# A change to a kernel

A Trainium2 kernel in Tile. Each change is traced through the code before it is run; then its result is given, and at the end why.

## The inputs

From the reference program:

~~~python
D_MODEL = 1024
BATCH = 1
SEQ = 256
DEPTH = 1
EPS = 1e-6
NEG_INF = -1e30
FORCE_SCORE = 1e9
ROPE_THETA = 500000.0
Q_BLOCK = 128
A_HEADS = 8
A_KV_HEADS = 2
A_HEAD_DIM = 64
A_ROPE_DIM = A_HEAD_DIM // 4
CMP_LEN = 32
CMP_STRIDE = 16
CMP_HIDDEN = 256
SLC_LEN = 64
SLC_TOPK = 16
WINDOW = 512
A_WIDTH = A_HEADS * A_HEAD_DIM
A_KV_WIDTH = A_KV_HEADS * A_HEAD_DIM
B_HEADS = 8
Q_LORA = 256
KV_LORA = 128
B_NOPE = 64
B_ROPE = 32
B_V = 64
B_QK = B_NOPE + B_ROPE
B_WIDTH = B_HEADS * B_V
MIX_WIDTH = A_WIDTH + B_WIDTH
IN_SIZES = (A_WIDTH, A_KV_WIDTH, A_KV_WIDTH, A_KV_WIDTH, A_KV_WIDTH, A_KV_WIDTH, A_KV_WIDTH,
            3 * A_HEADS, Q_LORA, KV_LORA, B_ROPE)
IN_WIDTH = sum(IN_SIZES)
P_HEADS = 8
N_KEYS = 128
N_EXPERTS = N_KEYS * N_KEYS
P_KEY_DIM = 256
P_TOPK = 16
P_CHUNK = 128
kernel_name = 'hybrid_nsa_mla_peer_layer'
~~~

The reference program's inputs, by name, type and shape:

~~~text
x: float32 [1, 256, 1024]
positions: int32 [1, 256]
norm1_gain: float32 [1, 1024]
w_in: float32 [1, 1024, 1720]
nsa_q_gain: float32 [1, 64]
nsa_kc_gain: float32 [1, 64]
nsa_ks_gain: float32 [1, 64]
nsa_kw_gain: float32 [1, 64]
cmp_pos: float32 [1, 32, 64]
cmp_k_w1: float32 [1, 2048, 256]
cmp_k_w2: float32 [1, 256, 64]
cmp_v_w1: float32 [1, 2048, 256]
cmp_v_w2: float32 [1, 256, 64]
mla_q_lora_gain: float32 [1, 256]
mla_w_uq: float32 [1, 256, 768]
mla_kv_lora_gain: float32 [1, 128]
mla_w_ukv: float32 [1, 128, 1024]
mla_q_gain: float32 [1, 96]
mla_k_gain: float32 [1, 96]
out_gain_a: float32 [1, 512]
out_gain_b: float32 [1, 512]
w_out: float32 [1, 1024, 1024]
norm2_gain: float32 [1, 1024]
peer_w_q: float32 [1, 1024, 2048]
peer_sub_keys: float32 [1, 8, 2, 128, 128]
peer_u: float32 [1, 16384, 1024]
peer_v: float32 [1, 16384, 1024]
~~~

## The kernel

This version passes the check below. Parts that the changes do not touch are left out, as marked.

~~~python
import numpy as np
import concourse.bacc as _bacc
import concourse.bass as bass
import concourse.tile as tile
from concourse import mybir
from concourse.bass_utils import run_bass_kernel_spmd
F32 = mybir.dt.float32
F32R = mybir.dt.float32r
F16 = mybir.dt.float16
BF16 = mybir.dt.bfloat16
I32 = mybir.dt.int32
U32 = mybir.dt.uint32
AF = mybir.ActivationFunctionType
ALU = mybir.AluOpType
AX = mybir.AxisListType
PSUM = bass.MemoryType.PSUM
EPS = 1e-6
NEG = -1e30
LOWEST = -3e38
ROPE_THETA = 500000.0
GSCALE = 32768.0
MAGIC = 12582912.0
TWO_PI = 6.283185307179586
PI_DOWN = 3.1415925025939941
C_ID = 0
C_SEL = 128
C_BLK = 256
C_CMN = 264
C_CM1 = 296
C_INV = 328
C_IOTA = 344
C_TRI = 472
C_I16 = 600
C_ONE = 616
C_N = 617
P_G1 = 0
P_G2 = 8
P_OG = 16
P_QL = 24
P_KVL = 26
P_POS = 27
P_N = 43
R_Q = 0
R_KS = 64
R_KW = 128
R_KC = 192
R_BQ = 256
R_BK = 352
R_N = 448
WIN_GROUPS = (256, 184, 256, 256, 256, 256, 256)
def _constants():
    c = np.zeros((128, C_N), np.float32)
    p = np.arange(128)
    c[:, C_ID:C_ID + 128] = np.eye(128)
    for r in range(4):
        for g in range(2):
            for n in range(15):
                c[g * 32 + n, C_SEL + r * 32 + g * 16 + n] = 1.0
    for m in range(8):
        c[m * 16:(m + 1) * 16, C_BLK + m] = 1.0
    for tt in range(2):
        t = tt * 128 + p
        for n in range(16):
            ok = (16 * n + 31 <= t) if n < 15 else np.zeros(128, bool)
            c[:, C_CMN + tt * 16 + n] = np.where(ok, 0.0, NEG if n < 15 else LOWEST)
            c[:, C_CM1 + tt * 16 + n] = ok
    c[:, C_INV:C_INV + 16] = (ROPE_THETA ** (-np.arange(0, 32, 2) / 32)).astype(np.float32)
    c[:, C_IOTA:C_IOTA + 128] = np.arange(128)
    c[:, C_TRI:C_TRI + 128] = np.where(np.arange(128)[None, :] <= p[:, None], 0.0, NEG)
    c[:, C_I16:C_I16 + 16] = np.arange(16)
    c[:, C_ONE] = 1.0
    return c
def body(tc, nc, ap, dbg=None):
    V, A, T, G, S = nc.vector, nc.scalar, nc.tensor, nc.gpsimd, nc.sync
    def tap(name, src):
        if dbg and name in dbg:
            S.dma_start(out=ap["dbg_" + name], in_=src)
    from contextlib import ExitStack
    with ExitStack() as ctx:
        pool = lambda name, bufs, **k: ctx.enter_context(tc.tile_pool(name=name, bufs=bufs, **k))
        cst = pool("cst", 1)
        big = pool("big", 1)
        rawp = pool("raw", 3)
        ring = pool("ring", 2)
        sm = pool("sm", 2)
        ps = pool("ps", 6, space=PSUM)
        acc = pool("acc", 2, space=PSUM)
        def slot(i, name, dt=F32):
            return big.tile([128, 4096], dt, tag="b%d" % i, name=name)
        class Ring:
            def __init__(self, ap, size, n):
                self.ap, self.size, self.n, self.i = ap, size, n, 0
            def __call__(self, w=None):
                o = (self.i % self.n) * self.size
                self.i += 1
                return self.ap[:, o:o + (w or self.size)]
        def bank(name):
            return ps.tile([128, 512], F32, tag="ps", name=name)
        def raw(name):
            return rawp.tile([128, 2048], F32, tag="raw", name=name)
        def small(shape, name, dt=F32, bufs=None):
            return sm.tile(shape, dt, tag=name, name=name, bufs=bufs or 2)
        def mm3(out, ahi, alo, bhi, blo, start, stop):
            T.matmul(out, lhsT=ahi, rhs=bhi, start=start, stop=False)
            T.matmul(out, lhsT=ahi, rhs=blo, start=False, stop=False)
            T.matmul(out, lhsT=alo, rhs=bhi, start=False, stop=stop)
        def rsqrt(out, ss, n, p=128, m=1):
            x = small([128, 16], "rs_x")[:p, :m]
            y = small([128, 16], "rs_y")[:p, :m]
            t = small([128, 16], "rs_t")[:p, :m]
            V.tensor_scalar(x, ss, 1.0 / n, EPS, op0=ALU.mult, op1=ALU.add)
            V.tensor_scalar(y.bitcast(U32), x.bitcast(U32), 1, None, op0=ALU.logical_shift_right)
            V.tensor_scalar(y.bitcast(I32), y.bitcast(I32), -1.0, float(0x5F3759DF), op0=ALU.mult, op1=ALU.add)
            V.tensor_scalar(x, x, -0.5, None, op0=ALU.mult)
            for i in range(3):
                o = out if i == 2 else y
                V.tensor_tensor(t, y, y, op=ALU.mult)
                V.tensor_tensor(t, t, x, op=ALU.mult)
                V.scalar_tensor_tensor(o, t, 1.5, y, op0=ALU.add, op1=ALU.mult)
# ... lines 120 to 129 left out
        for tt in range(2):
            S.dma_start(out=x[:, tt, :], in_=ap["x"][tt * 128:(tt + 1) * 128, :])
        con = cst.tile([128, C_N], F32, name="con")
        A.dma_start(out=con, in_=ap["con"])
        pp = cst.tile([128, P_N], F32, name="pp")
        A.dma_start(out=pp, in_=ap["pp"])
        ident = con[:, C_ID:C_ID + 128]
        one = con[:, C_ONE:C_ONE + 1]
        posi = cst.tile([128, 3], I32, name="posi")
        G.memset(posi, 0)
        for tt in range(2):
            A.dma_start(out=posi[:, tt:tt + 1], in_=bass.AP(tensor=ap["pos"].tensor, offset=tt * 128, ap=[[1, 128], [1, 1]]))
        for g in range(2):
            A.dma_start(out=posi[g * 32:g * 32 + 15, 2:3], in_=bass.AP(tensor=ap["pos"].tensor, offset=31, ap=[[16, 15], [1, 1]]))
        offs = np.cumsum([0] + [8 * g for g in WIN_GROUPS])
        def split_pack(src, i, w, name):
            r = raw(name)[:, :8 * w]
            S.dma_start(out=r, in_=src)
            d = slot(i, name + "s", F32R)
            hi, lo = d[:, :8 * w], d[:, 2048:2048 + 8 * w]
            A.activation(out=hi, in_=r, func=AF.Copy)
            V.tensor_tensor(lo, r, hi.bitcast(F32), op=ALU.subtract)
            return (hi.rearrange("p (k n) -> p k n", k=8), lo.rearrange("p (k n) -> p k n", k=8))
        def win_pack(gi, i):
            return split_pack(ap["win"][:, offs[gi]:offs[gi + 1]], i, WIN_GROUPS[gi], "win%d" % gi)
        def transposed_split(src, gain_col, dst):
            for tt in range(2):
                for kk in range(2):
                    b = bank("tx")
                    for k in range(4):
                        c = kk * 4 + k
                        T.transpose(b[:, k * 128:(k + 1) * 128], src[:, tt, c * 128:(c + 1) * 128], ident)
                    f = r_tsf().rearrange("p (k n) -> p k n", k=4)
                    V.tensor_tensor(f, b.rearrange("p (k n) -> p k n", k=4),
                                    pp[:, gain_col + kk * 4:gain_col + kk * 4 + 4, None].broadcast_to((128, 4, 128)), op=ALU.mult)
                    h = dst[:, kk * 4:kk * 4 + 4, 0, tt * 128:(tt + 1) * 128]
                    A.activation(out=h, in_=f, func=AF.Copy)
                    V.tensor_tensor(dst[:, kk * 4:kk * 4 + 4, 1, tt * 128:(tt + 1) * 128], f, h.bitcast(F32), op=ALU.subtract)
        def norm_rows(src, name):
            ss = small([128, 2], name + "_ss")
            rs = small([128, 2], name + "_rs")
            xs = xs1.rearrange("p (t d) -> p t d", t=2)
            for tt in range(2):
                A.activation(out=xs[:, tt, :], in_=src[:, tt, :], func=AF.Square, accum_out=ss[:, tt:tt + 1])
            rsqrt(rs, ss, 1024.0, 128, 2)
            for tt in range(2):
                V.tensor_scalar(xs[:, tt, :], src[:, tt, :], rs[:, tt:tt + 1], None, op0=ALU.mult)
            return xs
        xnT = cst.tile([128, 8, 2, 256], F32R, name="xnT", tag="xT")
        xs = norm_rows(x, "n1")
        transposed_split(xs, P_G1, xnT)
        rope = cst.tile([128, 4, 48], F32, name="rope")
        posf = cst.tile([128, 3], F32, name="posf")
        V.tensor_copy(posf, posi)
        ang, kf, cosf, sinf = (rope[:, i, :] for i in range(4))
        for i in range(3):
            V.tensor_scalar(ang[:, i * 16:(i + 1) * 16], con[:, C_INV:C_INV + 16], posf[:, i:i + 1], None, op0=ALU.mult)
        V.tensor_scalar(kf, ang, 1.0 / TWO_PI, None, op0=ALU.mult)
        V.tensor_scalar(kf, kf, MAGIC, None, op0=ALU.add)
        V.tensor_scalar(kf, kf, MAGIC, None, op0=ALU.subtract)
        c1 = 6.28125
        c2 = float(np.float32(round((TWO_PI - c1) * 2 ** 20) / 2 ** 20))
# ... lines 192 to 195 left out
        A.activation(out=sinf, in_=ang, func=AF.Sin)
        V.scalar_tensor_tensor(kf, ang, -1.0, ang, op0=ALU.mult, op1=ALU.max)
        V.tensor_scalar(kf, kf, -1.0, TWO_PI / 4, op0=ALU.mult, op1=ALU.add)
        A.activation(out=cosf, in_=kf, func=AF.Sin)
        V.tensor_scalar(ang, sinf, -1.0, None, op0=ALU.mult)
        nsin = ang
        def rotate(X, H, half, col, step, p=128, dst=None):
            cv = cosf[:p, col * 16:(col + 1) * 16:step][:, None, None, :].broadcast_to((p, H, 2, half))
            sv = sinf[:p, col * 16:(col + 1) * 16:step][:, None, :].broadcast_to((p, H, half))
            nv = nsin[:p, col * 16:(col + 1) * 16:step][:, None, :].broadcast_to((p, H, half))
            t1 = r_rt1(H * 2 * half)[:p].rearrange("p (h a f) -> p h a f", h=H, a=2)
            t2 = r_rt2(H * 2 * half)[:p].rearrange("p (h a f) -> p h a f", h=H, a=2)
            Xv = X.rearrange("p h (a f) -> p h a f", a=2)
            D = Xv if dst is None else dst.rearrange("p h (a f) -> p h a f", a=2)
            V.tensor_tensor(t1, Xv, cv, op=ALU.mult)
            V.tensor_tensor(t2[:, :, 0, :], Xv[:, :, 1, :], nv, op=ALU.mult)
            V.tensor_tensor(t2[:, :, 1, :], Xv[:, :, 0, :], sv, op=ALU.mult)
            V.tensor_tensor(D, t1, t2, op=ALU.add)
# ... lines 214 to 221 left out
        A.dma_start(out=wsm[:, 0:2560], in_=ap["wu"])
        rows = ap["rows"].tensor
        A.dma_start(out=gA[:, 0:8, :], in_=bass.AP(tensor=rows, offset=R_Q, ap=[[0, 128], [0, 8], [1, 64]]))
        A.dma_start(out=gA[:, 8:10, :], in_=bass.AP(tensor=rows, offset=R_KS, ap=[[0, 128], [0, 2], [1, 64]]))
        A.dma_start(out=gA[:, 10:12, :], in_=bass.AP(tensor=rows, offset=R_KW, ap=[[0, 128], [0, 2], [1, 64]]))
        A.dma_start(out=gB, in_=bass.AP(tensor=rows, offset=R_KC, ap=[[0, 128], [1, 256]]))
        A.dma_start(out=w2, in_=ap["w2"])
        V.tensor_scalar(gA[:, 0:8, :], gA[:, 0:8, :], 0.125, None, op0=ALU.mult)
        V.tensor_scalar(gB[:, 64:160], gB[:, 64:160], float(np.float32(96 ** -0.5)), None, op0=ALU.mult)
        gKC, gBQ, gBK = gB[:, 0:64], gB[:, 64:160], gB[:, 160:256]
        tri = cst.tile([128, 2, 128], BF16, name="tri")
        V.tensor_copy(tri[:, 0, :], con[:, C_TRI:C_TRI + 128])
        V.tensor_copy(tri[:, 1, :], ident)
        trim, idb = tri[:, 0, :], tri[:, 1, :]
        scrB = slot(7, "scrB")
        cqT = scrB[:, 3072:3584].rearrange("p (k t) -> p k t", k=2)
        ckvT = scrB[:, 3584:3840]
# ... lines 239 to 242 left out
        for tt in range(2):
# ... lines 244 to 263 left out
            V.reciprocal(gate[:, tt, :], gate[:, tt, :])
            bt = bank("lowT")
            for k in range(3):
                T.transpose(bt[:, k * 128:(k + 1) * 128], cqn[tt][:, k * 128:(k + 1) * 128], ident)
            for k in range(2):
                V.tensor_scalar(cqT[:, k, tt * 128:(tt + 1) * 128], bt[:, k * 128:(k + 1) * 128], pp[:, P_QL + k:P_QL + k + 1], None, op0=ALU.mult)
            V.tensor_scalar(ckvT[:, tt * 128:(tt + 1) * 128], bt[:, 256:384], pp[:, P_KVL:P_KVL + 1], None, op0=ALU.mult)
        hi1, lo1 = win_pack(2, 2)
        cm = slot(6, "cm")
        kT2 = cm[:, 0:1024].rearrange("p (v g t) -> p v g t", v=2, g=2)
        blk = cm[:, 1024:3072].rearrange("p (v c g n) -> p v c g n", v=2, c=16, g=2)
        b = bank("kvT")
        for v in range(2):
            for k in range(8):
                mm3(b[:, v * 256:(v + 1) * 256], hi1[:, k, v * 128:(v + 1) * 128], lo1[:, k, v * 128:(v + 1) * 128],
                    xnT[:, k, 0, :], xnT[:, k, 1, :], k == 0, k == 7)
        G.memset(cm[:, 1024:3072], 0.0)
        bv = b.rearrange("p (v t) -> p v t", v=2)
        for g in range(2):
            A.activation(out=kT2[0:64, :, g, :], in_=bv[g * 64:(g + 1) * 64, :, :], func=AF.Copy)
# ... lines 284 to 297 left out
        vB = ring.tile([128, 1024], F32, tag="hi", name="vB").rearrange("p (t n) -> p t n", t=2)
# ... lines 299 to 302 left out
        for tt in range(2):
# ... lines 304 to 347 left out
        for tt in range(2):
# ... lines 349 to 362 left out
            for r in range(4):
                T.transpose(bt[:, r * 128:(r + 1) * 128], qa[:, 2 * r:2 * r + 2, :], ident)
            A.activation(out=qTa[:, :, tsl], in_=bt.rearrange("p (r t) -> p r t", r=4), func=AF.Copy)
            bt = bank("aT2")
            for r in range(2):
                T.transpose(bt[:, r * 128:(r + 1) * 128], qa[:, 8 + 2 * r:10 + 2 * r, :], ident)
            A.activation(out=kTa[:, :, tsl], in_=bt[:, :256].rearrange("p (r t) -> p r t", r=2), func=AF.Copy)
        bh = bank("hid")
        for v in range(2):
            w1v = []
            for ch in range(2):
                w1 = raw("w1")
                S.dma_start(out=w1, in_=ap["w1"][v][:, ch * 2048:(ch + 1) * 2048])
                w1v.append(w1.rearrange("p (c m) -> p c m", c=8))
            for half in range(2):
                o = bh[:, (v * 2 + half) * 64:(v * 2 + half + 1) * 64]
                for c in range(16):
                    T.matmul(o, lhsT=w1v[c // 8][:, c % 8, half * 128:(half + 1) * 128], rhs=blk[:, v, c, :, :], start=(c == 0), stop=(c == 15))
        hg = cm[:, 3072:3328].rearrange("p (v f n) -> p v f n", v=2, f=2)
        A.activation(out=hg, in_=bh[:, :256].rearrange("p (v f n) -> p v f n", v=2, f=2), func=AF.Gelu_apprx_tanh)
        b2 = bank("cmp2")
        for v in range(2):
            for half in range(2):
                T.matmul(b2[:64, v * 64:(v + 1) * 64], lhsT=hg[:, v, half, :], rhs=w2[:, v, half, :], start=(half == 0), stop=(half == 1))
        kc = cm[:64, 3328:3392]
        vc = cm[:64, 3392:3456]
        Z = cm[:64, 3456:3584]
        kcT = cm[:, 3584:3648]
# ... lines 391 to 394 left out
        A.activation(out=kc, in_=b2[:64, 0:64], func=AF.Square, accum_out=ssc)
        rsqrt(rsc, ssc, 64.0, 64, 1)
        A.activation(out=vc, in_=b2[:64, 64:128], func=AF.Copy)
# ... lines 398 to 409 left out
        ro = cst.tile([128, 2, 2], F32, name="ro")
        ev = [0]
        def evac(dst, src):
            ev[0] ^= 1
            if ev[0]:
                A.activation(out=dst, in_=src, func=AF.Copy)
            else:
                V.tensor_copy(dst, src)
        def finish(o, tt, ab):
            tsl = slice(tt * 128, (tt + 1) * 128)
            ov = o.rearrange("p (c t) -> p c t", c=4)
# ... lines 421 to 432 left out
        PT = slot(3, "PT")
        for tt in (1, 0):
# ... lines 435 to 438 left out
            oB = acc.tile([128, 512], F32, tag="acc", name="oB")
            for hp in range(8 // hb):
# ... lines 441 to 449 left out
                P = Pt[:, (hp % 4) * 512:(hp % 4 + 1) * 512].rearrange("p (h n) -> p h n", h=hb)
# ... lines 451 to 470 left out
        for tt in (1, 0):
# ... lines 472 to 474 left out
            oA = acc.tile([128, 512], F32, tag="acc", name="oA")
# ... lines 476 to 543 left out
        hs = nc.dram_tensor("hs", (256, 1024), F32, kind="Internal").ap()
        for tt in range(2):
            S.dma_start(out=hs[tt * 128:(tt + 1) * 128, :], in_=h[:, tt, :])
        xtT = cst.tile([128, 8, 2, 256], F32R, name="xtT", tag="xT")
        xs = norm_rows(h, "n2")
        transposed_split(xs, P_G2, xtT)
        tap("xtT", xtT.bitcast(F32))
        def wtile(src, name):
            hi = ring.tile([128, 1024], F32R, tag="hi", name=name + "h")
            lo = ring.tile([128, 1024], F32R, tag="lo", name=name + "l")
            A.activation(out=hi, in_=src, func=AF.Copy)
            V.tensor_tensor(lo, src, hi.bitcast(F32), op=ALU.subtract)
            return hi, lo
        def xproj(out, hi, lo):
            hv = hi.rearrange("p (k m) -> p k m", k=8)
            lv = lo.rearrange("p (k m) -> p k m", k=8)
            for k in range(8):
                mm3(out, hv[:, k, :], lv[:, k, :], xtT[:, k, 0, :], xtT[:, k, 1, :], k == 0, k == 7)
        keys = slot(5, "keys")
        S.dma_start(out=keys[:, 0:2048], in_=ap["keys"])
        sqq = keys[:, 2048:3072]
        qT = slot(6, "qT").rearrange("p (m t) -> p m t", m=16)
        sc = slot(7, "sc").rearrange("p (t m n) -> p t m n", t=2, m=16)
        bss = acc.tile([128, 512], F32, tag="acc", name="qss")
        for m2 in range(8):
            r = raw("wq")
            S.dma_start(out=r, in_=ap["wq"][:, m2 * 2048:(m2 + 1) * 2048])
            b = bank("q")
            for i in range(2):
                hi, lo = wtile(r[:, i * 1024:(i + 1) * 1024], "wq")
                xproj(b[:, i * 256:(i + 1) * 256], hi, lo)
            A.activation(out=qT[:, 2 * m2:2 * m2 + 2, :], in_=b.rearrange("p (m t) -> p m t", m=2), func=AF.Copy)
            sqv = sqq[:, (m2 % 2) * 512:(m2 % 2 + 1) * 512]
            A.activation(out=sqv, in_=b, func=AF.Square)
            for tt in range(2):
                for i in range(2):
                    T.matmul(bss[:, tt * 8 + m2:tt * 8 + m2 + 1], lhsT=sqv[:, i * 256 + tt * 128:i * 256 + (tt + 1) * 128], rhs=one,
                             start=(i == 0), stop=(i == 1))
            bs = bank("s")
            for tt in range(2):
                for i in range(2):
                    m = 2 * m2 + i
                    T.matmul(bs[:, (tt * 2 + i) * 128:(tt * 2 + i + 1) * 128], lhsT=qT[:, m, tt * 128:(tt + 1) * 128],
                             rhs=keys[:, m * 128:(m + 1) * 128], start=True, stop=True)
            V.tensor_copy(sc[:, :, 2 * m2:2 * m2 + 2, :], bs.rearrange("p (t m n) -> p t m n", t=2, m=2))
        rq = cst.tile([128, 16], F32, name="rq")
        rsqrt(rq, bss[:, 0:16], 256.0, 128, 16)
        tk = slot(0, "tk")
        cand = tk[:, 0:2048].rearrange("p (h a b) -> p h a b", h=8, a=16)
        candf = tk[:, 0:2048].rearrange("p (h n) -> p h n", h=8)
        top = tk[:, 2048:2304].rearrange("p (m k) -> p m k", m=16)
        ixf = tk[:, 2304:2560].rearrange("p (m k) -> p m k", m=16)
        vals = tk[:, 2560:2688].rearrange("p (h k) -> p h k", h=8)
        res = tk[:, 2688:2688 + 384].rearrange("p (a m) -> p a m", a=3)
        abf = tk[:, 3072:3328].rearrange("p (a m) -> p a m", a=2)
        eq = sqq
        ixu = cst.tile([128, 16, 16], U32, name="ixu")
        ciu = cst.tile([128, 8, 16], U32, name="ciu")
        abu = cst.tile([128, 2, 128], U32, name="abu")
        idxT = cst.tile([128, 2, 2, 128], F32, name="idxT")
        gT = cst.tile([128, 2, 2, 128], F32, name="gT")
        ghx = cst.tile([128, 128], F16, name="ghx")
        def topk_steps(tt):
            for m in range(16):
                v8 = top[:, m, :]
                s = sc[:, tt, m, :]
                V.max(out=v8[:, 0:8], in_=s)
                V.max_index(out=ixu[:, m, 0:8], in_max=v8[:, 0:8], in_values=s)
                V.match_replace(out=s, in_to_replace=v8[:, 0:8], in_values=s, imm_value=LOWEST)
                V.max(out=v8[:, 8:16], in_=s)
                V.max_index(out=ixu[:, m, 8:16], in_max=v8[:, 8:16], in_values=s)
                yield
            V.tensor_copy(ixf, ixu)
            tv = top.rearrange("p (h two) k -> p h two k", two=2)
            V.tensor_tensor(cand, tv[:, :, 0, :, None].broadcast_to((128, 8, 16, 16)), tv[:, :, 1, None, :].broadcast_to((128, 8, 16, 16)), op=ALU.add)
            yield
            for h in range(8):
                v8 = vals[:, h, :]
                s = candf[:, h, :]
                V.max(out=v8[:, 0:8], in_=s)
                V.max_index(out=ciu[:, h, 0:8], in_max=v8[:, 0:8], in_values=s)
                V.match_replace(out=s, in_to_replace=v8[:, 0:8], in_values=s, imm_value=LOWEST)
                V.max(out=v8[:, 8:16], in_=s)
                V.max_index(out=ciu[:, h, 8:16], in_max=v8[:, 8:16], in_values=s)
                yield
            cf = ciu.rearrange("p h k -> p (h k)")
            V.tensor_scalar(abu[:, 0, :], cf, 4, None, op0=ALU.logical_shift_right)
            V.tensor_scalar(abu[:, 1, :], cf, 15, None, op0=ALU.bitwise_and)
            V.tensor_copy(abf, abu)
            iv = ixf.rearrange("p (h two) k -> p h two k", two=2)
            i16 = con[:, C_I16:C_I16 + 16]
            for w in range(2):
                for q in range(2):
                    e4 = eq.rearrange("p (h k a) -> p h k a", h=4, k=16)
                    e3 = eq.rearrange("p (m a) -> p m a", m=64)
                    V.tensor_tensor(e3, i16[:, None, :].broadcast_to((128, 64, 16)),
                                    abf[:, w, q * 64:(q + 1) * 64, None].broadcast_to((128, 64, 16)), op=ALU.is_equal)
                    V.tensor_tensor(e4, e4, iv[:, q * 4:(q + 1) * 4, w, None, :].broadcast_to((128, 4, 16, 16)), op=ALU.mult)
                    V.tensor_reduce(out=res[:, w, q * 64:(q + 1) * 64], in_=e3, axis=AX.X, op=ALU.add)
                    yield
            g = res[:, 2, :].rearrange("p (h k) -> p h k", h=8)
            V.tensor_tensor(g, vals, vals[:, :, 0:1].broadcast_to((128, 8, 16)), op=ALU.subtract)
            V.tensor_tensor(g, g, rq[:, tt * 8:(tt + 1) * 8, None].broadcast_to((128, 8, 16)), op=ALU.mult)
            A.activation(out=g, in_=g, func=AF.Exp)
            s8 = small([128, 8], "s8")
            V.tensor_reduce(out=s8, in_=g, axis=AX.X, op=ALU.add)
            V.reciprocal(s8, s8)
            V.tensor_scalar(s8, s8, GSCALE, None, op0=ALU.mult)
            V.tensor_tensor(g, g, s8[:, :, None].broadcast_to((128, 8, 16)), op=ALU.mult)
            bt = bank("rT")
            for i in range(3):
                T.transpose(bt[:, i * 128:(i + 1) * 128], res[:, i, :], ident)
            V.tensor_copy(idxT[:, tt, :, :], bt[:, 0:256].rearrange("p (a t) -> p a t", a=2))
            V.tensor_copy(ghx, bt[:, 256:384])
            V.tensor_copy(gT[:, tt, 0, :], ghx)
            V.tensor_tensor(gT[:, tt, 1, :], bt[:, 256:384], gT[:, tt, 0, :], op=ALU.subtract)
            yield
        def all_topk():
            for tt in range(2):
                yield from topk_steps(tt)
        work = all_topk()
        Bt = []
        for j2 in range(64):
            if j2 % 8 == 0:
                Bt.append(slot((2, 3, 4, 1, 6, 5, 7, 0)[j2 // 8], "B%d" % (j2 // 8)).rearrange("p (j t) -> p j t", j=16))
            r = raw("u")
            S.dma_start(out=r, in_=ap["u"][j2])
            b = bank("a")
            for i in range(2):
                hi, lo = wtile(r[:, i * 1024:(i + 1) * 1024], "u")
                xproj(b[:, i * 256:(i + 1) * 256], hi, lo)
            jj = (j2 % 8) * 2
            A.activation(out=Bt[-1][:, jj:jj + 2, :], in_=b.rearrange("p (j t) -> p j t", j=2), func=AF.Gelu_apprx_tanh)
            if j2 >= 2:
                for _ in range(2):
                    next(work, None)
        for _ in work:
            pass
        iot = cst.tile([128, 128], F16, name="iot")
        V.tensor_copy(iot, con[:, C_IOTA:C_IOTA + 128])
        for t4 in range(64):
            b = bank("g")
            for i in range(4):
                t = t4 * 4 + i
                tt, tl = t // 128, t % 128
                o = small([128, 3, 128], "oh", F16, bufs=8)
                V.tensor_scalar(o[:, 0, :], iot, idxT[:, tt, 0, tl:tl + 1], None, op0=ALU.is_equal)
                for q in range(2):
                    V.tensor_scalar(o[:, 1 + q, :], iot, idxT[:, tt, 1, tl:tl + 1], gT[:, tt, q, tl:tl + 1], op0=ALU.is_equal, op1=ALU.mult)
                for q in range(2):
                    T.matmul(b[:, i * 128:(i + 1) * 128], lhsT=o[:, 0, :], rhs=o[:, 1 + q, :], start=(q == 0), stop=(q == 1))
            bv = b.rearrange("p (i j) -> p i j", i=4)
            for jb in range(8):
                dst = Bt[jb][:, :, t4 * 4:t4 * 4 + 4]
                V.tensor_tensor(dst, bv[:, :, jb * 16:(jb + 1) * 16].rearrange("p i j -> p j i"), dst, op=ALU.mult)
        ya = [[bank("y") for n in range(2)] for tt in range(2)]
        for j2 in range(64):
            r = raw("v")
            S.dma_start(out=r, in_=ap["v"][:, j2 * 2048:(j2 + 1) * 2048])
            for i in range(2):
                j = j2 * 2 + i
                hi, lo = wtile(r[:, i * 1024:(i + 1) * 1024], "v")
                w = Bt[j // 16][:, j % 16, :]
                wh = ring.tile([128, 2, 256], F32R, tag="w", name="w")
                A.activation(out=wh[:, 0, :], in_=w, func=AF.Copy)
                V.tensor_tensor(wh[:, 1, :], w, wh[:, 0, :].bitcast(F32), op=ALU.subtract)
                for tt in range(2):
                    tsl = slice(tt * 128, (tt + 1) * 128)
                    for q, src in ((0, hi), (0, lo), (1, hi)):
                        for n in range(2):
                            T.matmul(ya[tt][n], lhsT=wh[:, q, tsl], rhs=src[:, n * 512:(n + 1) * 512],
                                     start=(j == 0 and q == 0 and src is hi), stop=(j == 127 and q == 1))
        hr = raw("hr").rearrange("p (t d) -> p t d", t=2)
        for tt in range(2):
            S.dma_start(out=hr[:, tt, :], in_=hs[tt * 128:(tt + 1) * 128, :])
        for tt in range(2):
            for n in range(2):
                hv = hr[:, tt, n * 512:(n + 1) * 512]
                V.scalar_tensor_tensor(hv, ya[tt][n], 1.0 / GSCALE, hv, op0=ALU.mult, op1=ALU.add)
                S.dma_start(out=ap["out"][tt * 128:(tt + 1) * 128, n * 512:(n + 1) * 512], in_=hv)
IN_SIZES = (512, 128, 128, 128, 128, 128, 128, 24, 256, 128, 32)
def layout(x, positions, norm1_gain, w_in,
# ... lines 726 to 728 left out
           out_gain_a, out_gain_b, w_out,
           norm2_gain, peer_w_q, peer_sub_keys, peer_u, peer_v):
    n = np.asarray
    off = np.cumsum((0,) + IN_SIZES)
# ... lines 733 to 746 left out
    wukv = n(mla_w_ukv)[0].reshape(128, 8, 2, 64).transpose(0, 2, 1, 3).reshape(128, 1024)
    wu = np.concatenate([n(mla_w_uq)[0].reshape(2, 128, 768).transpose(1, 0, 2).reshape(128, 1536), wukv], axis=1)
    w1 = np.stack([n(m)[0].reshape(16, 128, 256).transpose(1, 0, 2).reshape(128, 4096) for m in (cmp_k_w1, cmp_v_w1)])
    w2 = np.stack([n(m)[0].reshape(2, 128, 64).transpose(1, 0, 2) for m in (cmp_k_w2, cmp_v_w2)], axis=1).reshape(128, 256)
    wo = n(w_out)[0]
    woa = wo[:512].reshape(2, 4, 64, 1024).transpose(1, 0, 2, 3).reshape(4, 128, 1024)
    wo = np.concatenate([woa, wo[512:].reshape(4, 128, 1024)], axis=0)
    wout = wo.reshape(8, 128, 4, 256).transpose(1, 2, 0, 3).reshape(128, 8192)
    wq = n(peer_w_q)[0].reshape(8, 128, 16, 128).transpose(1, 2, 0, 3).reshape(128, 16384)
    keys = n(peer_sub_keys)[0].reshape(16, 128, 128).transpose(2, 0, 1).reshape(128, 2048)
    u = n(peer_u)[0].reshape(128, 64, 2, 8, 128).transpose(1, 4, 2, 3, 0).reshape(64, 128, 2048)
    v = n(peer_v)[0].reshape(128, 131072)
    d = dict(x=n(x)[0], pos=n(positions), con=_constants(), pp=pp, rows=rows, win=win, wu=wu, w1=w1, w2=w2,
             wout=wout, wq=wq, keys=keys, u=u, v=v)
    return {k: np.ascontiguousarray(a) for k, a in d.items()}
def kernel(x, positions, norm1_gain, w_in,
           nsa_q_gain, nsa_kc_gain, nsa_ks_gain, nsa_kw_gain,
# ... lines 764 to 774 left out
    ap = {k: nc.dram_tensor(k, a.shape, mybir.dt.from_np(a.dtype), kind="ExternalInput").ap() for k, a in arrays.items()}
    ap["out"] = nc.dram_tensor("out", (256, 1024), F32, kind="ExternalOutput").ap()
# ... lines 777 to 781 left out
~~~

## The check

Each version is built for the chip and then run in the instruction-level simulator with its race detector on. The run must end, and the outputs must be finite and agree with the reference within bounds. A version can fail by a data race, a semaphore race, a deadlock, NaN or inf, wrong values, a read of memory that it has not written, or a refusal by the build. The simulator fills memory that was never written with NaN and refuses most reads of bytes that still belong to an earlier tile. Tile gives a tile its slot at its first write; tiles of one tag take their slots in the order in which the code first writes them, while other ready work may be reordered; a deadlock over slots is found when the kernel is built.

## Change 1, to the kernel above

~~~diff
--- before.py
+++ after.py
@@ -79,12 +79,12 @@
     with ExitStack() as ctx:
         pool = lambda name, bufs, **k: ctx.enter_context(tc.tile_pool(name=name, bufs=bufs, **k))
         cst = pool("cst", 1)
-        big = pool("big", 1)
-        rawp = pool("raw", 3)
-        ring = pool("ring", 2)
+        rawp = pool("raw", 5)
+        ring = pool("ring", 3)
         sm = pool("sm", 2)
-        ps = pool("ps", 6, space=PSUM)
-        acc = pool("acc", 2, space=PSUM)
+        ps = pool("ps", 4, space=PSUM)
+        acc = pool("acc", 4, space=PSUM)
+        big = tc.alloc_tile_pool(name="big", bufs=1)
         def slot(i, name, dt=F32):
             return big.tile([128, 4096], dt, tag="b%d" % i, name=name)
         class Ring:
@@ -97,7 +97,7 @@
         def bank(name):
             return ps.tile([128, 512], F32, tag="ps", name=name)
         def raw(name):
-            return rawp.tile([128, 2048], F32, tag="raw", name=name)
+            return rawp.tile([128, 1024], F32, tag="raw", name=name)
         def small(shape, name, dt=F32, bufs=None):
             return sm.tile(shape, dt, tag=name, name=name, bufs=bufs or 2)
         def mm3(out, ahi, alo, bhi, blo, start, stop):
@@ -143,12 +143,14 @@
             A.dma_start(out=posi[g * 32:g * 32 + 15, 2:3], in_=bass.AP(tensor=ap["pos"].tensor, offset=31, ap=[[16, 15], [1, 1]]))
         offs = np.cumsum([0] + [8 * g for g in WIN_GROUPS])
         def split_pack(src, i, w, name):
-            r = raw(name)[:, :8 * w]
-            S.dma_start(out=r, in_=src)
             d = slot(i, name + "s", F32R)
             hi, lo = d[:, :8 * w], d[:, 2048:2048 + 8 * w]
-            A.activation(out=hi, in_=r, func=AF.Copy)
-            V.tensor_tensor(lo, r, hi.bitcast(F32), op=ALU.subtract)
+            for q in range(2):
+                r = raw(name)[:, :4 * w]
+                cs = slice(q * 4 * w, (q + 1) * 4 * w)
+                S.dma_start(out=r, in_=src[:, cs])
+                A.activation(out=hi[:, cs], in_=r, func=AF.Copy)
+                V.tensor_tensor(lo[:, cs], r, hi[:, cs].bitcast(F32), op=ALU.subtract)
             return (hi.rearrange("p (k n) -> p k n", k=8), lo.rearrange("p (k n) -> p k n", k=8))
         def win_pack(gi, i):
             return split_pack(ap["win"][:, offs[gi]:offs[gi + 1]], i, WIN_GROUPS[gi], "win%d" % gi)
@@ -178,7 +180,8 @@
         xnT = cst.tile([128, 8, 2, 256], F32R, name="xnT", tag="xT")
         xs = norm_rows(x, "n1")
         transposed_split(xs, P_G1, xnT)
-        rope = cst.tile([128, 4, 48], F32, name="rope")
+        cm = slot(6, "cm")
+        rope = cm[:, 3648:3840].rearrange("p (a n) -> p a n", a=4)
         posf = cst.tile([128, 3], F32, name="posf")
         V.tensor_copy(posf, posi)
         ang, kf, cosf, sinf = (rope[:, i, :] for i in range(4))
@@ -229,7 +232,7 @@
         V.tensor_scalar(gA[:, 0:8, :], gA[:, 0:8, :], 0.125, None, op0=ALU.mult)
         V.tensor_scalar(gB[:, 64:160], gB[:, 64:160], float(np.float32(96 ** -0.5)), None, op0=ALU.mult)
         gKC, gBQ, gBK = gB[:, 0:64], gB[:, 64:160], gB[:, 160:256]
-        tri = cst.tile([128, 2, 128], BF16, name="tri")
+        tri = cm[:, 3840:3968].bitcast(BF16).rearrange("p (a n) -> p a n", a=2)
         V.tensor_copy(tri[:, 0, :], con[:, C_TRI:C_TRI + 128])
         V.tensor_copy(tri[:, 1, :], ident)
         trim, idb = tri[:, 0, :], tri[:, 1, :]
@@ -269,7 +272,6 @@
                 V.tensor_scalar(cqT[:, k, tt * 128:(tt + 1) * 128], bt[:, k * 128:(k + 1) * 128], pp[:, P_QL + k:P_QL + k + 1], None, op0=ALU.mult)
             V.tensor_scalar(ckvT[:, tt * 128:(tt + 1) * 128], bt[:, 256:384], pp[:, P_KVL:P_KVL + 1], None, op0=ALU.mult)
         hi1, lo1 = win_pack(2, 2)
-        cm = slot(6, "cm")
         kT2 = cm[:, 0:1024].rearrange("p (v g t) -> p v g t", v=2, g=2)
         blk = cm[:, 1024:3072].rearrange("p (v c g n) -> p v c g n", v=2, c=16, g=2)
         b = bank("kvT")
@@ -370,14 +372,14 @@
         bh = bank("hid")
         for v in range(2):
             w1v = []
-            for ch in range(2):
+            for ch in range(4):
                 w1 = raw("w1")
-                S.dma_start(out=w1, in_=ap["w1"][v][:, ch * 2048:(ch + 1) * 2048])
-                w1v.append(w1.rearrange("p (c m) -> p c m", c=8))
+                S.dma_start(out=w1, in_=ap["w1"][v][:, ch * 1024:(ch + 1) * 1024])
+                w1v.append(w1.rearrange("p (c m) -> p c m", c=4))
             for half in range(2):
                 o = bh[:, (v * 2 + half) * 64:(v * 2 + half + 1) * 64]
                 for c in range(16):
-                    T.matmul(o, lhsT=w1v[c // 8][:, c % 8, half * 128:(half + 1) * 128], rhs=blk[:, v, c, :, :], start=(c == 0), stop=(c == 15))
+                    T.matmul(o, lhsT=w1v[c // 4][:, c % 4, half * 128:(half + 1) * 128], rhs=blk[:, v, c, :, :], start=(c == 0), stop=(c == 15))
         hg = cm[:, 3072:3328].rearrange("p (v f n) -> p v f n", v=2, f=2)
         A.activation(out=hg, in_=bh[:, :256].rearrange("p (v f n) -> p v f n", v=2, f=2), func=AF.Gelu_apprx_tanh)
         b2 = bank("cmp2")
@@ -548,61 +550,73 @@
         xs = norm_rows(h, "n2")
         transposed_split(xs, P_G2, xtT)
         tap("xtT", xtT.bitcast(F32))
-        def wtile(src, name):
-            hi = ring.tile([128, 1024], F32R, tag="hi", name=name + "h")
-            lo = ring.tile([128, 1024], F32R, tag="lo", name=name + "l")
-            A.activation(out=hi, in_=src, func=AF.Copy)
-            V.tensor_tensor(lo, src, hi.bitcast(F32), op=ALU.subtract)
-            return hi, lo
-        def xproj(out, hi, lo):
-            hv = hi.rearrange("p (k m) -> p k m", k=8)
-            lv = lo.rearrange("p (k m) -> p k m", k=8)
-            for k in range(8):
-                mm3(out, hv[:, k, :], lv[:, k, :], xtT[:, k, 0, :], xtT[:, k, 1, :], k == 0, k == 7)
-        keys = slot(5, "keys")
-        S.dma_start(out=keys[:, 0:2048], in_=ap["keys"])
-        sqq = keys[:, 2048:3072]
-        qT = slot(6, "qT").rearrange("p (m t) -> p m t", m=16)
-        sc = slot(7, "sc").rearrange("p (t m n) -> p t m n", t=2, m=16)
-        bss = acc.tile([128, 512], F32, tag="acc", name="qss")
-        for m2 in range(8):
-            r = raw("wq")
-            S.dma_start(out=r, in_=ap["wq"][:, m2 * 2048:(m2 + 1) * 2048])
-            b = bank("q")
-            for i in range(2):
-                hi, lo = wtile(r[:, i * 1024:(i + 1) * 1024], "wq")
-                xproj(b[:, i * 256:(i + 1) * 256], hi, lo)
-            A.activation(out=qT[:, 2 * m2:2 * m2 + 2, :], in_=b.rearrange("p (m t) -> p m t", m=2), func=AF.Copy)
-            sqv = sqq[:, (m2 % 2) * 512:(m2 % 2 + 1) * 512]
-            A.activation(out=sqv, in_=b, func=AF.Square)
-            for tt in range(2):
-                for i in range(2):
-                    T.matmul(bss[:, tt * 8 + m2:tt * 8 + m2 + 1], lhsT=sqv[:, i * 256 + tt * 128:i * 256 + (tt + 1) * 128], rhs=one,
-                             start=(i == 0), stop=(i == 1))
-            bs = bank("s")
-            for tt in range(2):
-                for i in range(2):
-                    m = 2 * m2 + i
-                    T.matmul(bs[:, (tt * 2 + i) * 128:(tt * 2 + i + 1) * 128], lhsT=qT[:, m, tt * 128:(tt + 1) * 128],
-                             rhs=keys[:, m * 128:(m + 1) * 128], start=True, stop=True)
-            V.tensor_copy(sc[:, :, 2 * m2:2 * m2 + 2, :], bs.rearrange("p (t m n) -> p t m n", t=2, m=2))
-        rq = cst.tile([128, 16], F32, name="rq")
-        rsqrt(rq, bss[:, 0:16], 256.0, 128, 16)
-        tk = slot(0, "tk")
+        big.release()
+        bpool = pool("bp", 1, reuse_waits="tile")
+        B = bpool.tile([128, 128, 256], F32, name="B")
+        Bf = B.rearrange("p j t -> p (j t)")
+        qT = Bf[:, 64 * 256:80 * 256].rearrange("p (m t) -> p m t", m=16)
+        keys = Bf[:, 80 * 256:88 * 256]
+        sqq = Bf[:, 88 * 256:92 * 256]
+        tk = Bf[:, 96 * 256:112 * 256]
+        sc = Bf[:, 112 * 256:128 * 256].rearrange("p (t m n) -> p t m n", t=2, m=16)
         cand = tk[:, 0:2048].rearrange("p (h a b) -> p h a b", h=8, a=16)
         candf = tk[:, 0:2048].rearrange("p (h n) -> p h n", h=8)
         top = tk[:, 2048:2304].rearrange("p (m k) -> p m k", m=16)
         ixf = tk[:, 2304:2560].rearrange("p (m k) -> p m k", m=16)
         vals = tk[:, 2560:2688].rearrange("p (h k) -> p h k", h=8)
-        res = tk[:, 2688:2688 + 384].rearrange("p (a m) -> p a m", a=3)
+        res = tk[:, 2688:3072].rearrange("p (a m) -> p a m", a=3)
         abf = tk[:, 3072:3328].rearrange("p (a m) -> p a m", a=2)
+        ixu = tk[:, 3328:3584].bitcast(U32).rearrange("p (m k) -> p m k", m=16)
+        ciu = tk[:, 3584:3712].bitcast(U32).rearrange("p (h k) -> p h k", h=8)
+        abu = tk[:, 3712:3968].bitcast(U32).rearrange("p (a m) -> p a m", a=2)
         eq = sqq
-        ixu = cst.tile([128, 16, 16], U32, name="ixu")
-        ciu = cst.tile([128, 8, 16], U32, name="ciu")
-        abu = cst.tile([128, 2, 128], U32, name="abu")
-        idxT = cst.tile([128, 2, 2, 128], F32, name="idxT")
-        gT = cst.tile([128, 2, 2, 128], F32, name="gT")
-        ghx = cst.tile([128, 128], F16, name="ghx")
+        rq = cst.tile([128, 16], F32, name="rq")
+        idx = cst.tile([128, 2, 256], F16, name="idx")
+        gf = cst.tile([128, 2, 256], F16, name="gf")
+        iot = cst.tile([128, 128, 4], F16, name="iot")
+        V.tensor_copy(iot, con[:, C_IOTA:C_IOTA + 128, None].broadcast_to((128, 128, 4)))
+        S.dma_start(out=keys, in_=ap["keys"])
+        state = {"done": 0, "routed": 0}
+        NQ, NU = 16, 128
+        N = NQ + 2 * NU
+        raws, parts, pend = {}, {}, {}
+        def load(s):
+            if s >= N:
+                return
+            r = raw("raw")
+            if s < NQ:
+                src = ap["wq"][:, s * 1024:(s + 1) * 1024]
+            elif s < NQ + NU:
+                src = ap["u"][s - NQ]
+            else:
+                src = ap["v"][:, (s - NQ - NU) * 1024:(s - NQ - NU + 1) * 1024]
+            S.dma_start(out=r, in_=src)
+            raws[s] = r
+        def split(s):
+            if s >= N:
+                return
+            src = raws.pop(s)
+            hi = ring.tile([128, 1024], F32R, tag="hi", name="hi")
+            lo = ring.tile([128, 1024], F32R, tag="lo", name="lo")
+            A.activation(out=hi, in_=src, func=AF.Copy)
+            e = G if (s < NQ + NU and s % 2) else V
+            e.tensor_tensor(lo, src, hi.bitcast(F32), op=ALU.subtract)
+            w = None
+            if s >= NQ + NU:
+                j = s - NQ - NU
+                w = ring.tile([128, 2, 256], F32R, tag="w", name="w", bufs=2)
+                A.activation(out=w[:, 0, :], in_=B[:, j, :], func=AF.Copy)
+                V.tensor_tensor(w[:, 1, :], B[:, j, :], w[:, 0, :].bitcast(F32), op=ALU.subtract)
+            parts[s] = (hi, lo, w)
+        def xproj(out, s):
+            hi, lo, _ = parts.pop(s)
+            hv = hi.rearrange("p (k m) -> p k m", k=8)
+            lv = lo.rearrange("p (k m) -> p k m", k=8)
+            for k in range(8):
+                for q in range(2):
+                    T.matmul(out, lhsT=hv[:, k, :], rhs=xtT[:, k, q, :], start=(k == 0 and q == 0), stop=False)
+            for k in range(8):
+                T.matmul(out, lhsT=lv[:, k, :], rhs=xtT[:, k, 0, :], start=False, stop=(k == 7))
         def topk_steps(tt):
             for m in range(16):
                 v8 = top[:, m, :]
@@ -650,75 +664,131 @@
             V.reciprocal(s8, s8)
             V.tensor_scalar(s8, s8, GSCALE, None, op0=ALU.mult)
             V.tensor_tensor(g, g, s8[:, :, None].broadcast_to((128, 8, 16)), op=ALU.mult)
+            yield
             bt = bank("rT")
             for i in range(3):
                 T.transpose(bt[:, i * 128:(i + 1) * 128], res[:, i, :], ident)
-            V.tensor_copy(idxT[:, tt, :, :], bt[:, 0:256].rearrange("p (a t) -> p a t", a=2))
-            V.tensor_copy(ghx, bt[:, 256:384])
-            V.tensor_copy(gT[:, tt, 0, :], ghx)
-            V.tensor_tensor(gT[:, tt, 1, :], bt[:, 256:384], gT[:, tt, 0, :], op=ALU.subtract)
+            tsl = slice(tt * 128, (tt + 1) * 128)
+            V.tensor_copy(idx[:, :, tsl], bt[:, 0:256].rearrange("p (a t) -> p a t", a=2))
+            V.tensor_copy(gf[:, 0, tsl], bt[:, 256:384])
+            V.tensor_tensor(gf[:, 1, tsl], bt[:, 256:384], gf[:, 0, tsl], op=ALU.subtract)
             yield
-        def all_topk():
+        def onehots(t4):
+            tsl = slice(t4 * 4, t4 * 4 + 4)
+            o2 = small([128, 128, 4], "o2", F16, bufs=1)
+            o = small([128, 3, 128, 4], "oh", F16)
+            bc = lambda a: a[:, None, tsl].broadcast_to((128, 128, 4))
+            V.tensor_tensor(o[:, 0], iot, bc(idx[:, 0, :]), op=ALU.is_equal)
+            V.tensor_tensor(o2, iot, bc(idx[:, 1, :]), op=ALU.is_equal)
+            for q in range(2):
+                V.tensor_tensor(o[:, 1 + q], o2, bc(gf[:, q, :]), op=ALU.mult)
+            return o
+        def route_mm(o):
+            b = acc.tile([128, 512], F32, tag="acc", name="g").rearrange("p (i j) -> p i j", i=4)
+            for i in range(4):
+                for q in range(2):
+                    T.matmul(b[:, i, :], lhsT=o[:, 0, :, i], rhs=o[:, 1 + q, :, i], start=(q == 0), stop=(q == 1))
+            return b
+        def route_out(b, t4):
+            n = state["done"]
+            bv = b.rearrange("p i j -> p j i")
+            tsl = slice(t4 * 4, t4 * 4 + 4)
+            V.tensor_tensor(B[:, :n, tsl], bv[:, :n, :], B[:, :n, tsl], op=ALU.mult)
+            if n < 128:
+                A.activation(out=B[:, n:, tsl], in_=bv[:, n:, :], func=AF.Copy)
+            state["routed"] = t4 * 4 + 4
+        def work_steps():
             for tt in range(2):
                 yield from topk_steps(tt)
-        work = all_topk()
-        Bt = []
-        for j2 in range(64):
-            if j2 % 8 == 0:
-                Bt.append(slot((2, 3, 4, 1, 6, 5, 7, 0)[j2 // 8], "B%d" % (j2 // 8)).rearrange("p (j t) -> p j t", j=16))
-            r = raw("u")
-            S.dma_start(out=r, in_=ap["u"][j2])
-            b = bank("a")
-            for i in range(2):
-                hi, lo = wtile(r[:, i * 1024:(i + 1) * 1024], "u")
-                xproj(b[:, i * 256:(i + 1) * 256], hi, lo)
-            jj = (j2 % 8) * 2
-            A.activation(out=Bt[-1][:, jj:jj + 2, :], in_=b.rearrange("p (j t) -> p j t", j=2), func=AF.Gelu_apprx_tanh)
-            if j2 >= 2:
+            q1 = q2 = None
+            for t4 in range(66):
+                if q2 is not None:
+                    route_out(q2, t4 - 2)
+                q2 = route_mm(q1) if q1 is not None else None
+                q1 = onehots(t4) if t4 < 64 else None
+                yield
+                yield
+        work = work_steps()
+        with tc.manual_schedule():
+            for s in range(4):
+                load(s)
+            split(0)
+            split(1)
+            bss = acc.tile([128, 512], F32, tag="acc", name="qss")
+            b = None
+            for s in range(NQ):
+                load(s + 4)
+                split(s + 2)
+                if s % 2 == 0:
+                    b = bank("q")
+                m2 = s // 2
+                xproj(b[:, (s % 2) * 256:(s % 2) * 256 + 256], s)
+                if s % 2 == 0:
+                    if s:
+                        pend["scores"]()
+                    continue
+                A.activation(out=qT[:, 2 * m2:2 * m2 + 2, :], in_=b.rearrange("p (m t) -> p m t", m=2), func=AF.Copy)
+                sqv = sqq[:, (m2 % 2) * 512:(m2 % 2 + 1) * 512]
+                A.activation(out=sqv, in_=b, func=AF.Square)
+                def scores(m2=m2, sqv=sqv):
+                    for tt in range(2):
+                        for i in range(2):
+                            T.matmul(bss[:, tt * 8 + m2:tt * 8 + m2 + 1], lhsT=sqv[:, i * 256 + tt * 128:i * 256 + (tt + 1) * 128],
+                                     rhs=one, start=(i == 0), stop=(i == 1))
+                    bs = bank("s")
+                    for tt in range(2):
+                        for i in range(2):
+                            m = 2 * m2 + i
+                            T.matmul(bs[:, (tt * 2 + i) * 128:(tt * 2 + i + 1) * 128], lhsT=qT[:, m, tt * 128:(tt + 1) * 128],
+                                     rhs=keys[:, m * 128:(m + 1) * 128], start=True, stop=True)
+                    A.activation(out=sc[:, :, 2 * m2:2 * m2 + 2, :], in_=bs.rearrange("p (t m n) -> p t m n", t=2, m=2), func=AF.Copy)
+                pend["scores"] = scores
+                if s > 2:
+                    for _ in range(2):
+                        next(work, None)
+            for s in range(NQ, NQ + NU):
+                j = s - NQ
+                load(s + 4)
+                split(s + 2)
+                if s % 2 == 0:
+                    b = bank("a")
+                xproj(b[:, (s % 2) * 256:(s % 2) * 256 + 256], s)
+                if j == 0:
+                    pend["scores"]()
+                    rsqrt(rq, bss[:, 0:16], 256.0, 128, 16)
+                if s % 2:
+                    td = state["routed"]
+                    dst = B[:, j - 1:j + 1, :]
+                    bv = b.rearrange("p (j t) -> p j t", j=2)
+                    if td < 256:
+                        A.activation(out=dst[:, :, td:], in_=bv[:, :, td:], func=AF.Gelu_apprx_tanh)
+                    if td > 0:
+                        a = ring.tile([128, 2, 256], F32, tag="w", name="gl", bufs=2)
+                        A.activation(out=a[:, :, :td], in_=bv[:, :, :td], func=AF.Gelu_apprx_tanh)
+                        V.tensor_tensor(dst[:, :, :td], a[:, :, :td], dst[:, :, :td], op=ALU.mult)
+                    state["done"] = j + 1
                 for _ in range(2):
                     next(work, None)
-        for _ in work:
-            pass
-        iot = cst.tile([128, 128], F16, name="iot")
-        V.tensor_copy(iot, con[:, C_IOTA:C_IOTA + 128])
-        for t4 in range(64):
-            b = bank("g")
-            for i in range(4):
-                t = t4 * 4 + i
-                tt, tl = t // 128, t % 128
-                o = small([128, 3, 128], "oh", F16, bufs=8)
-                V.tensor_scalar(o[:, 0, :], iot, idxT[:, tt, 0, tl:tl + 1], None, op0=ALU.is_equal)
-                for q in range(2):
-                    V.tensor_scalar(o[:, 1 + q, :], iot, idxT[:, tt, 1, tl:tl + 1], gT[:, tt, q, tl:tl + 1], op0=ALU.is_equal, op1=ALU.mult)
-                for q in range(2):
-                    T.matmul(b[:, i * 128:(i + 1) * 128], lhsT=o[:, 0, :], rhs=o[:, 1 + q, :], start=(q == 0), stop=(q == 1))
-            bv = b.rearrange("p (i j) -> p i j", i=4)
-            for jb in range(8):
-                dst = Bt[jb][:, :, t4 * 4:t4 * 4 + 4]
-                V.tensor_tensor(dst, bv[:, :, jb * 16:(jb + 1) * 16].rearrange("p i j -> p j i"), dst, op=ALU.mult)
-        ya = [[bank("y") for n in range(2)] for tt in range(2)]
-        for j2 in range(64):
-            r = raw("v")
-            S.dma_start(out=r, in_=ap["v"][:, j2 * 2048:(j2 + 1) * 2048])
-            for i in range(2):
-                j = j2 * 2 + i
-                hi, lo = wtile(r[:, i * 1024:(i + 1) * 1024], "v")
-                w = Bt[j // 16][:, j % 16, :]
-                wh = ring.tile([128, 2, 256], F32R, tag="w", name="w")
-                A.activation(out=wh[:, 0, :], in_=w, func=AF.Copy)
-                V.tensor_tensor(wh[:, 1, :], w, wh[:, 0, :].bitcast(F32), op=ALU.subtract)
+            for _ in work:
+                pass
+            ya = [[bank("y") for n in range(2)] for tt in range(2)]
+            for s in range(NQ + NU, N):
+                j = s - NQ - NU
+                load(s + 4)
+                split(s + 2)
+                hi, lo, wh = parts.pop(s)
                 for tt in range(2):
                     tsl = slice(tt * 128, (tt + 1) * 128)
                     for q, src in ((0, hi), (0, lo), (1, hi)):
                         for n in range(2):
                             T.matmul(ya[tt][n], lhsT=wh[:, q, tsl], rhs=src[:, n * 512:(n + 1) * 512],
                                      start=(j == 0 and q == 0 and src is hi), stop=(j == 127 and q == 1))
-        hr = raw("hr").rearrange("p (t d) -> p t d", t=2)
+        hr = [raw("hr") for tt in range(2)]
         for tt in range(2):
-            S.dma_start(out=hr[:, tt, :], in_=hs[tt * 128:(tt + 1) * 128, :])
+            S.dma_start(out=hr[tt], in_=hs[tt * 128:(tt + 1) * 128, :])
         for tt in range(2):
             for n in range(2):
-                hv = hr[:, tt, n * 512:(n + 1) * 512]
+                hv = hr[tt][:, n * 512:(n + 1) * 512]
                 V.scalar_tensor_tensor(hv, ya[tt][n], 1.0 / GSCALE, hv, op0=ALU.mult, op1=ALU.add)
                 S.dma_start(out=ap["out"][tt * 128:(tt + 1) * 128, n * 512:(n + 1) * 512], in_=hv)
 IN_SIZES = (512, 128, 128, 128, 128, 128, 128, 24, 256, 128, 32)
@@ -754,7 +824,7 @@
     wout = wo.reshape(8, 128, 4, 256).transpose(1, 2, 0, 3).reshape(128, 8192)
     wq = n(peer_w_q)[0].reshape(8, 128, 16, 128).transpose(1, 2, 0, 3).reshape(128, 16384)
     keys = n(peer_sub_keys)[0].reshape(16, 128, 128).transpose(2, 0, 1).reshape(128, 2048)
-    u = n(peer_u)[0].reshape(128, 64, 2, 8, 128).transpose(1, 4, 2, 3, 0).reshape(64, 128, 2048)
+    u = n(peer_u)[0].reshape(128, 128, 8, 128).transpose(1, 3, 2, 0).reshape(128, 128, 1024)
     v = n(peer_v)[0].reshape(128, 131072)
     d = dict(x=n(x)[0], pos=n(positions), con=_constants(), pp=pp, rows=rows, win=win, wu=wu, w1=w1, w2=w2,
              wout=wout, wq=wq, keys=keys, u=u, v=v)
~~~

### Trace

**Step 1. Hunks, in order.**
- Pools: `raw` bufs 3→5, `ring` 2→3, `ps` 6→4, `acc` 2→4. `big` becomes a pool that can be released.
- `raw`: width 2048→1024.
- `split_pack`: two halves of `4 * w` columns.
- `rope`, `tri`: moved into `cm[:, 3648:3968]`. `cm = slot(6, "cm")` is made earlier.
- `w1`: four chunks per `v`, indexed `c // 4`, `c % 4`.
- Last part: `big.release()`, one `B` [128,128,256], routing scratch inside it, `load`/`split`/`xproj` by stage `s`, G for some `lo` parts, routing interleaved, all under `manual_schedule`. Tag `w` has `bufs=2`, shared by names `w` and `gl`.
- Output: `hr` as two tiles.
- `layout`: `u` becomes [128,128,1024].

**Step 2. Space.** `B` is 128 × 256 × 4 = 131072 bytes, the same as eight 16384-byte slots. Known changes elsewhere: `raw` 24576→20480; `hi`/`lo` 16384→24576; `oh` 6144→6144; new `o2` +1024. In `cst`, 8448 bytes leave (rope 768, tri 512, ixu 1024, ciu 512, abu 1024, idxT 2048, gT 2048, ghx 256, iot 256) and 3 × 1024 arrive. Net: -4096 + 8192 + 1024 - 5376 = -256. The full total cannot be formed, because lines are left out. PSUM is 4 + 4 = 8 banks, the number the Trainium skill's PSUM page gives.

**Step 3. Early hunks.** For `w = 184` the halves are [0:736] and [736:1472], which cover all 1472 columns. `cm` users printed: kT2 to 1024, blk to 3072, hg to 3328, kc/vc/Z/kcT to 3648, rope to 3840, tri to 3968. No overlap is visible. Whether tag `b6` has another user between the old and new place lies in left-out lines. For `w1`, c = 15 selects chunk 3, column 3, and five raw buffers hold four chunks.

**Step 4. Layout of u.** `reshape(128, 128, 8, 128).transpose(1, 3, 2, 0)` gives (j, d, k, i), and `xproj` reads it as k blocks of 128 i with d on partitions. It agrees with the old order.

**Step 5. Is topk ahead of its scores?** `scores` for m2 = 0 runs at s = 2, and the first two `next(work)` run at s = 3 on m = 0, 1. At s = 15 steps m = 12, 13 run, after m2 = 6 was done at s = 14. At j = 0 m2 = 7 is scored and `rq` made before m = 14, 15. Every read has its writer ahead.

**Step 6. Can routing or gelu overwrite scratch in B?** One `topk_steps` yields 16 + 1 + 8 + 4 + 1 + 1 = 31 times, so two take 62. The NQ loop supplies 14, then two per j: the 62nd falls at j = 23. Rows up to 23 lie below qT's row 64. `onehots(0)` runs at j = 24, and the first `route_out` at j = 26, which writes `B[:, n:, tsl]` over tk and sc after their last reads. Scratch is dead by then.

**Step 7. Does each B element get gate times gelu?** At j = 27, `td` is 8: columns 0:8 hold gates written with n = 26 and n = 26, since `done` is still 26 when j = 26 routes and routes for t4 = 1 run at j = 27 after the gelu. Correction: t4 = 1 routes after j = 27's evacuation, so `td` there is 4, and rows 26, 27 of columns 4: receive gelu, then a multiply with n = 28. Both cases give the product. The last `route_out` (63) is at j = 24 + 65 = 89, so from j = 91 on `td` is 256.

**Step 8. Operands.** G reads `src` and `hi` and writes `lo`, all SBUF. The skill bars GPSIMD from PSUM, and no such operand appears. Indices up to 127 are exact in F16. `acc` holds `bss` until j = 0; `g` starts much later.

**Step 9. Raw, hi and lo slots.** At stage s, raws s+2, s+3, s+4 are live, within five. `hi`/`lo` of s, s+1, s+2 are live, within three.

**Step 10. Tag `w`, two slots. Who holds them where the u loop meets v?** `split` makes a `w` when `s >= NQ + NU`, that is 144.
- s = 142 (j = 126): `split(s + 2)` makes w(144), slot one. The `gl` of s = 141 was consumed by its multiply and can be released.
- s = 143 (j = 127): `split(s + 2)` makes w(145), slot two.
- Still s = 143, odd, `td` = 256 > 0: `a = ring.tile([128, 2, 256], F32, tag="w", name="gl", bufs=2)` needs a third slot.

w(144) is read last by the matmuls of s = 144, `lhsT=wh[:, q, tsl]`; w(145) by those of s = 145. So `gl` waits on s = 144's matmuls.

**Step 11. Could those matmuls go ahead first?** They write `ya`, four `bank("y")` tiles of tag `ps`, which now has four slots. One of these is still held by `b = bank("a")` of s = 142/143, whose only reader is `A.activation(out=a[:, :, :td], in_=bv[:, :, :td], ...)`, the write of `gl`. With `td` = 256 the other gelu is skipped. The fourth `ya` bank thus cannot be had until that activation runs. Both tt = 0 and tt = 1 read w(144), and all four banks must be written before it is released.

The circle: `gl` first write → release of w(144) → matmuls of s = 144 into all four `ya` → slot of `b` → the gelu that writes `gl`. It rests on slot counts, so no reordering or engine choice breaks it. Tag order fixes w(144), w(145), gl. Under a scheduler that keeps code order it sticks sooner still, since the readers come later.

**Step 12. Steady v loop.** `split(s + 2)` also makes a third `w` while w(s) awaits matmuls issued after it. Per-engine order alone would let T finish s first; strict code order would not. How `manual_schedule` treats this is not shown, and the finding does not need it.

**Step 13. Weighing.** Values, layout, aliasing and operands held up where printed. The slot cycle at s = 143 is certain and would be met while the kernel is built, before any value is computed. The forecast is a deadlock over slots of tag `w`, closed through the `ps` banks.

Verdict before the run: it deadlocks (chance of passing: 4 in 100).

### Result

The version deadlocked.

~~~text
DeadlockException: Deadlock detected!
Tile gl_7984 (needed by I-7985, InstActivation from kernel.py::767) is waiting for a slot of tag 'w' of pool 'ring' (bufs=2); all of that tag's slots are held by w_7923, w_7957.
Tile raw_8054 (needed by I-8055, InstDMACopy from kernel.py::593) is waiting for a slot of tag 'raw' (without tag= or offset=, a tile's tag is its name) of pool 'raw' (bufs=5); all of that tag's slots are held by raw_7917, raw_7951, raw_7991, raw_8012, raw_8033.
Tile y_7990 (needed by I-8007, InstMatmult from kernel.py::784) is waiting for a slot of tag 'ps' of pool 'ps' (bufs=4); all of that tag's slots are held by a_7926, y_7987, y_7988, y_7989.
If the tiles on a line above must be live at the same time, raise bufs= for their tag or give some of them another tag.
  line 847, in kernel: with tile.TileContext(nc) as tc:
~~~

## Trying a fix

Steps 10 and 11 found it: `gl_7984` is the `gl` of s = 143, `w_7923` and `w_7957` are w(144) and w(145), and `a_7926` keeps the fourth `y` bank. The `raw_8054` line follows from the stall. Moving one `split` needs no extra SBUF.

~~~diff
--- before.py
+++ after.py
@@ -750,5 +750,4 @@
                 j = s - NQ
                 load(s + 4)
-                split(s + 2)
                 if s % 2 == 0:
                     b = bank("a")
@@ -768,4 +767,5 @@
                         V.tensor_tensor(dst[:, :, :td], a[:, :, :td], dst[:, :, :td], op=ALU.mult)
                     state["done"] = j + 1
+                split(s + 2)
                 for _ in range(2):
                     next(work, None)
~~~

At s = 143 `gl` now takes the slot beside w(144), its multiply frees that slot, and w(145) follows. The gelu also frees the bank for the fourth `ya`. In the v loop w(146) waits only for matmuls of s = 144, whose operands are then ready. Counts and space are unchanged. The remaining risk is a fault that the failed build hid, such as reuse of the released pool by `B`, or a race or wrong value. Chance of passing: 80 in 100.

The patched version passed the check.

The run confirms that w(145) taken after the last `gl` lets the kernel build and pass; the patched version was not run on a chip. It cures the circle at `bufs=2` and drops no part of the change. It gives up code-order lead: in every stage of the `u` loop `split(s + 2)` now follows `xproj` and any evacuation, though only the last trip needed that. No second place with this slip is visible.

## Why change 1 failed

The rule that decides is the slot counts of the code plus the stated rule that tiles of one tag are first written in code order. A tile prefetched under tag `w` therefore keeps its slot until its own readers run, whatever the next request in that tag still has to free. Before the change nothing could close this circle: in the printed lines `w` tiles were made only in the last loop, beside their matmuls, and the `u` loop had no `gl`.

On a chip. The build stops while the instructions are being ordered, so no program exists and nothing reaches a chip.

The trace in hindsight. The forecast was right, by the cause that the message prints. Steps 10 and 11 decided it: the slot census at s = 142 and 143, then the fourth `ya` bank.

Step 7 first says "At j = 27, `td` is 8". The value is 4, because only `route_out(q2, 0)` at j = 26 had run. The same step corrects it, and the last route at j = 89 recounts. Its multiply with n = 28 holds for columns 4:12 only; later columns are routed with a larger n, which still covers rows 26 and 27, so the product stands.

Step 12's doubt is settled: the patched version still makes w(146) in `split(s + 2)` before the matmuls of s = 144, so a third `w` ahead of them in code does not block. Step 3 left other users of `b6` open, and step 2 left the full space total open, both for left-out lines. The patched version, which keeps those lines, was not stopped by either.

To carry over. When a change prefetches tiles across a loop boundary under a tag that the ending loop also uses, count that tag's slots in code order over the last trips, and check whether the prefetched tiles' readers need anything, such as a slot in any pool, that must wait for the blocked tile's writer. Here it was a PSUM slot.
